# A change to a kernel

A Trainium2 kernel in raw Bass. Each change is traced through the code before it is run; then its result is given, and at the end why.

## The inputs

From the reference program:

~~~python
D_MODEL = 1024
BATCH = 1
SEQ = 512
DEPTH = 2
GRID_W = 64
CTX_LEN = 256
D_MIX = D_MODEL
BRANCH_W = D_MIX // 2
A_HEADS = 8
A_QK = BRANCH_W // (2 * A_HEADS)
A_V = 2 * A_QK
CONV_W = 3
C_HEADS = 8
C_HEAD_DIM = BRANCH_W // C_HEADS
NA_KH = 8
NA_KW = 16
D_GROUPS = 8
D_GROUP_W = BRANCH_W // D_GROUPS
Q_BLOCK = 128
ROPE_BASE = 10000.0
EPS = 1e-6
N_EVEN = (DEPTH + 1) // 2
N_ODD = DEPTH // 2
EVEN_IN = 8 * BRANCH_W
ODD_IN = 6 * BRANCH_W
DEPTH_2 = 1
SSD_HEADS = 8
SSD_HEAD_DIM = 64
SSD_D = SSD_HEADS * SSD_HEAD_DIM
SSD_GROUPS = 2
SSD_STATE = 128
SSD_CONV = 4
SSD_CHUNK = 128
SSD_CONV_DIM = SSD_D + 2 * SSD_GROUPS * SSD_STATE
SSD_COLS = SSD_D + SSD_CONV_DIM + SSD_HEADS
RWKV_HEADS = 8
RWKV_HEAD_DIM = 64
RWKV_D = RWKV_HEADS * RWKV_HEAD_DIM
DECAY_LORA = 64
AAA_LORA = 64
GATE_LORA = 128
RWKV_COLS = 3 * RWKV_D + DECAY_LORA + AAA_LORA + GATE_LORA
RWKV_GN_EPS = 64e-5
D_MIX_2 = SSD_D + RWKV_D
D_IN = SSD_COLS + RWKV_COLS
D_FF = 2816
FFN_CONV = 3
NORM_EPS = 1e-6
def setup_inputs(seed=0):
    out = dict(first_inputs(seed))
    for name, value in second_inputs(seed + 1).items():
        if name != "x":
            out[name + "_2"] = value
    return out
def setup_inputs(seed=0):
    import zlib
    import numpy as np
    out = dict(_drawn_inputs(seed))
    spreads = {}
    factors = {'lam_a': 8.0,
     'rpb_c': 6.343,
     'ssd_conv_b_2': 3.525,
     'ssd_d_2': 3.027,
     'rwkv_w2_2': 8.0,
     'rwkv_a0_2': 4.118,
     'rwkv_k_k_2': 3.667,
     'rwkv_k_a_2': 2.803,
     'rwkv_ln_w_2': 3.634,
     'rwkv_ln_b_2': 8.0,
     'ffn_conv_b_2': 3.793}
    for name, (base, spread) in spreads.items():
        noise = np.random.default_rng([zlib.crc32(name.encode()), seed]).standard_normal(out[name].shape)
        drawn = base * np.exp(spread * noise) if base else spread * noise
        out[name] = __import__('jax').numpy.asarray(drawn.astype(out[name].dtype))
    for name, factor in factors.items():
        out[name] = (out[name] * factor).astype(out[name].dtype)
    return out
~~~

## The kernel

This version passes the check below. Parts that the changes do not touch are left out, as marked.

~~~python
import math
from contextlib import ExitStack
import concourse.bass as bass
import numpy as np
from concourse import mybir
F32 = mybir.dt.float32
F32R = mybir.dt.float32r
ALU = mybir.AluOpType
ACT = mybir.ActivationFunctionType
AX = mybir.AxisListType
P = 128
D = 1024
KD = D // P
S = 512
# ... lines 15 to 19 left out
BW = 512
FT = BW // P
EPS = 1e-6
BANK = 512
A_HEADS = 8
# ... lines 25 to 35 left out
RW_CHUNK = 64
# ... lines 37 to 41 left out
    def __init__(self, eng, sem, base=0):
        self.eng, self.sem, self.base, self.n = eng, sem, base, 0
# ... lines 44 to 50 left out
class Env:
    def at(self, name, shape, dtype, offset):
        return self.nc.alloc_sbuf_tensor_at(name, shape, dtype, offset=offset)
# ... lines 54 to 56 left out
    def chunk_parts(self, name):
        return [self.at(f"{name}_weight_parts{s}", [P, 2, KD, CW], F32R, self.parts_at + s * 8 * KD * CW) for s in range(2)]
# ... lines 59 to 70 left out
def bank(env, b, width=BANK, at=0):
    return env.PS[:, b * BANK + at : b * BANK + at + width]
CW = 256
# ... lines 74 to 76 left out
        self.env, self.prefix, self.offset = env, prefix, offset
# ... lines 78 to 81 left out
class Ring:
    def __init__(self, env, name, source, chunks, parts, ahead=False):
        self.env, self.nc, self.source, self.chunks, self.parts = env, env.nc, source, chunks, parts
        self.hi_done, self.lo_done = env.semaphore(name + "_weights_hi"), env.semaphore(name + "_weights_lo")
# ... lines 86 to 88 left out
        env.raw_count[0] += 16 * ((chunks - 1) // 2)
        env.raw_count[1] += 16 * (chunks // 2 - 1)
# ... lines 91 to 97 left out
    def load_rest(self, sp):
        if self.chunks >= 4:
            with sp.Fori(1, self.chunks // 2) as i:
                for s in range(2):
                    self.load(sp, 2 * i + s, s)
        if self.chunks % 2:
            self.load(sp, self.chunks - 1, 0)
    def prefetch_next(self, sp, following):
        for s in range(2):
            sp.wait_ge(self.lo_done, self.chunks - (self.chunks - 1 - s) % 2)
# ... lines 108 to 120 left out
    def all_lo(self, pool, first=0):
        with pool.Fori(first, self.chunks // 2) as i:
            for s in range(2):
                self.lo(pool, 2 * i + s, s)
        if self.chunks % 2:
            self.lo(pool, self.chunks - 1, 0)
    def transposed(self, s, f, out, tokens, cols=P):
        env = self.env
# ... lines 129 to 137 left out
        env = self.env
# ... lines 139 to 147 left out
def weight_halves(env, name, offsets, order=(0, 1)):
    wide = [env.at(f"{name}_half{i}", [P, 2, KD, BANK], F32R, offset) for i, offset in enumerate(offsets)]
    return wide, [wide[order[c // 2]][:, :, :, c % 2 * CW : (c % 2 + 1) * CW] for c in range(D // CW)]
def split_hi(env, mix, g, t, tok=None):
    tok = env.tok if tok is None else tok
    return env.nc.scalar.copy(tok[:, 0, g * FT : (g + 1) * FT, t * P : (t + 1) * P], mix[g][:, :, t * P : (t + 1) * P])
def split_lo(env, eng, mix, g, t, tok=None):
# ... lines 155 to 158 left out
def stage_out(env, name, streams, mix, ring, wide, next_ring, lead, home_free, junk, first_side=0, split_tiles=1, begun=0):
# ... lines 160 to 165 left out
    sem = lambda n: env.semaphore(f"{name}_{n}")
    mix_hi, mix_lo, product, squared, based, root_ready, gated, added = (
        sem("mix_hi"), sem("mix_lo"), sem("product"), sem("squared"), sem("based"), sem("root"), sem("gated"), sem("added"))
    resquared, reroot, inverse, scaled, turned, affine_done, hi_done, lo_done, step = (
        sem("resquared"), sem("reroot"), sem("inverse"), sem("scaled"), sem("turned"), sem("affine"), sem("hi_done"), sem("lo_done"),
        sem("step"))
# ... lines 172 to 182 left out
    with nc.Block() as block:
        @block.sync
        def _(sp):
            for s in range(2):
                sp.wait_ge(ring.lo_done, ring.chunks - 1 + s)
                sp.dma_start(env.raw[s][:], next_ring.source[s]).then_inc(env.raw_in[s], 16)
        @block.gpsimd
        def _(pool):
            for c in range(2, ring.chunks):
# ... lines 192 to 195 left out
        def _(act):
# ... lines 197 to 199 left out
            def square(i, h):
                if done[i, h] > 1:
                    act.wait_ge(squared, done[i, h] - 1)
                act.wait_ge(product, done[i, h])
# ... lines 204 to 229 left out
            for i in range(0, tiles, 2):
                if i == tiles - 2:
                    for s in range(2):
                        next_ring.hi(act, 0, s, home_free and (product, home_free))
# ... lines 234 to 247 left out
        def _(pe):
            def multiply(i, h, turned_tile=None):
# ... lines 250 to 264 left out
                m.then_inc(product, 1)
# ... lines 266 to 291 left out
        def _(dve):
# ... lines 293 to 325 left out
            for i in range(0, tiles, 2):
# ... lines 327 to 329 left out
                affine(i)
                if i < tiles - 2:
                    lo(i)
                invert(i + 1)
                affine(i + 1)
                if i == tiles - 2:
# ... lines 336 to 342 stand in the diff
        for j in range(4):
            m = env.nc.tensor.matmul(
                env.PS[32 * j : 32 * (j + 1), b * BANK + at : b * BANK + at + MW], cond[:, k, :], slot[:, k, j * MW : (j + 1) * MW],
                start=k == 0, stop=k == KD - 1)
    return m
def mod_columns(env, b, mod_row, chunks):
    halves = env.ident[:].rearrange("p (k x) -> p k x", x=2 * 32)
    for i, n in enumerate(chunks):
        for h in range(2):
            out = env.PS[h * MW : (h + 1) * MW, b * BANK + 4 * i : b * BANK + 4 * (i + 1)].rearrange("p (k r) -> p k r", r=2)
            m = env.nc.tensor.matmul(out, mod_row[:, n * MW : (n + 1) * MW], halves[:, :, 32 * h : 32 * h + 2], start=True, stop=True)
# ... lines 354 to 362 left out
def load_even_head(eng, head, parts, stack, arrived, which=(0, 1)):
    r = head % (P // A_QK)
    rows = slice(r * A_QK, (r + 1) * A_QK)
    for part in which:
        for j, z in ((0, 2 * part), (1, part), (0, 2 * part + 1), (1, part + 2)):
            source = parts[part][j]
            source = source[rows, 0::2, :] if source.shape[1] == FT else source[rows]
            eng.dma_start(stack[head % 2][z * A_QK : (z + 1) * A_QK, j].bitcast(F32), source.bitcast(F32)).then_inc(arrived[head % 2], 16)
def stage_even_mixer(env, ring, out_ring, wide, pT, vN, taps, homes, mix):
    nc, A = env.nc, env.A
    EARLY, TILES = 2 * EVEN_EARLY, 2 * (EVEN_EARLY + EVEN_LATE)
    GROUP = P // A_QK
    UNITS = A_HEADS * NT
    PAIRS, HEAD_PAIRS = UNITS // 2, NT // 2
    LED = 3
    SPLITS = 15, 16, 17, 18
    SQUARES = 40, 42, 44, 49
    with ExitStack() as ctx:
        sem = lambda n: env.semaphore("even_" + n)
        sb = lambda n, shape: ctx.enter_context(nc.sbuf_tensor("mixer_" + n, shape, F32))
        front = Region(env, "front", homes["turned"])
        cond, npre = front("cond", [P, KD, 32]), front("npre", [P, 2, KD, 2])
        lam, lam_t, lam_s, ss = front("lam", [P, 4, A_QK]), front("lam_t", [P, A_QK]), front("lam_s", [P, 2]), front("ss", [P, NT])
        slot_bytes = 4 * KD * CW
        slot_homes = [env.tok_at + s * slot_bytes for s in range(4)] + [env.parts_at + (2 + s) * slot_bytes for s in range(2)]
        slot_homes += [homes["head_hi"], homes["pT"] + 8 * NT * D]
        slots = [nc.alloc_sbuf_tensor_at(f"front_w{n}", [P, KD, CW], F32, offset=at) for n, at in enumerate(slot_homes)]
        flat = pT[:].rearrange("p n t -> p (n t)")
# ... lines 391 to 397 stand in the diff
        tables = env.at("front_tables", [P, 2, S], F32, homes["gate2"])
        swapped = [env.at(f"front_swapped{j}", [P, S], F32, homes["gates"] + 4 * S * j) for j in range(2)]
        exchange = env.at("front_exchange", [P, P], F32, homes["gates"] + 8 * S)
        conv = pT[:, E_Q * FT, :]
        stack = [env.at(f"da_stack{h}", [P, 2, 2, ST], F32R, homes[("x", "gate2")[h]]) for h in range(2)]
        ex_one = env.at("da_exp_one", [P, ST], F32, homes["x"] + 16 * ST)
        ex_zero = [env.at(f"da_exp_zero{b}", [P, ST], F32, homes["gates"] + 4 * ST * b) for b in range(2)]
        atT = [env.at(f"da_turned{b}", [P, ST], F32, homes["turned"] + 4 * ST * b) for b in range(2)]
        head_hi = [env.at(f"da_head_hi{j}", [P, 2, ST], F32R, homes["head_hi"] + 8 * ST * j) for j in range(2)]
        head_lo = [env.at(f"da_head_lo{j}", [P, FT, ST], F32R, homes["pT"] + 4 * (E_Q + j) * FT * ST) for j in range(2)]
        small = Region(env, "da", homes["x"] + 20 * ST)
# ... lines 409 to 411 left out
        head_sq = env.at("da_squares", [P, FT, ST], F32, homes["head_hi"])
        root = env.at("da_root", [P, P], F32, homes["turned"])
        head_mean = env.at("da_head_mean", [P, 64], F32, homes["turned"] + 4 * ST)
# ... lines 415 to 418 left out
        w_in = [sem(f"w_mod_in{n}") for n in range(MOD_FIRST)]
        mod_ready, mod_added, cols_ready, affine = sem("mod_ready"), sem("mod_added"), sem("cols_ready"), sem("affine")
        lam_dot, lam_exp, step = sem("lam_dot"), sem("lam_exp"), sem("step")
        squares, mean_ready, root_ready, inverse_ready, scaled, scaled_c, turned_in, raw_even, raw_odd = (
            sem("squares"), sem("mean"), sem("root"), sem("inverse"), sem("scaled"), sem("scaled_c"), sem("turned_in"), sem("raw_even"),
            sem("raw_odd"))
        normed_x, normed_c_even, normed_c_odd = sem("normed_x"), sem("normed_c_even"), sem("normed_c_odd")
# ... lines 426 to 432 stand in the diff
        stacked, scores_ready = env.even_stacked, [sem(f"scores{m}") for m in range(2)]
        max_ready, exp_done, combined, turned = [sem(f"max{m}") for m in range(2)], [sem(f"exp{m}") for m in range(2)], sem("combined"), sem("turned")
        turned_out, pv_ready, o_out, unit_step = sem("turned_out"), sem("pv"), sem("o_out"), sem("unit_step")
        squared, mean_made, bias_made, o_mean, o_root, inverted, spread_ready, o_normed, mixed_hi, x_back = (
            sem("squared"), sem("mean_made"), sem("bias_made"), sem("o_mean"), sem("o_root"), sem("inverted"), sem("spread"), sem("o_normed"),
            sem("mixed_hi"), sem("x_back"))
# ... lines 439 to 443 left out
        x_bank = lambda n: bank(env, 6 if n >= EARLY else (6, 5)[n % 2])
        c_bank = lambda n: bank(env, 7 if n >= EARLY else (7, 4)[n % 2], L)
        v_bank = lambda n: bank(env, 6 + n % 2, CW)
        vjobs = [(s, t) for s in range(2) for t in range(NT)]
        V_LED = len(vjobs) - LED - 1
# ... lines 449 to 452 left out
        second_parts = lambda part, f: ring.parts[1][:, part, :, f * P : (f + 1) * P]
        job_part = lambda j, part: env.tok[:, part, jobs[j][1], job_cols(j)]
        home = lambda n: (E_Q, E_K, E_G, E_G, E_Z, E_Z, E_G)[n // FT] * FT + n % FT
        product = lambda n: n // FT in (3, 5)
        copies = lambda n: sum(not product(i) for i in range(n))
# ... lines 458 to 464 stand in the diff
        sum_column = lambda hh, qt: hh // 2 * 16 + 2 * qt + hh % 2
        spread_banks, gate_banks = (4, 0, 2, 4), (0, 4, 2)
        score = lambda m, n: env.PS[:, 2 * m * BANK : 2 * m * BANK + n]
        def x_made(eng, n):
            eng.wait_ge(*((tile_ready, n + 1) if n < EARLY else (x_ready, n - EARLY + 1)))
        def c_made(eng, n):
            eng.wait_ge(*((tile_ready, n + 1) if n < EARLY else (c_ready, n - EARLY + 1)))
# ... lines 472 to 474 left out
        with nc.Block() as block:
            @block.sync
            def _(sp):
                def weights(c):
                    sp.dma_start(env.raw[c % 2][:], A["w_in_even"][c]).then_inc(env.raw_in[c % 2], 16)
                def head(h):
                    if h >= 2:
                        sp.wait_ge(scores_ready[1], NT * (h - 1))
                    if h == GROUP:
                        sp.wait_ge(head_lo_done, 8)
                    lo = [head_lo[j][:, h // GROUP :: 2, :] for j in range(2)]
                    load_even_head(sp, h, [[head_hi[j][:] for j in range(2)], lo], stack, stacked)
                sp.dma_start(cond[:], A["cond"]).then_inc(cond_in, 16)
                sp.dma_start(env.X[:], A["x"].rearrange("(t p) d -> p t d", p=P)).then_inc(x_in, 16)
                sp.dma_start(env.CX[:], A["ctx"].rearrange("(t p) d -> p t d", p=P)).then_inc(c_in, 16)
                for n in range(MOD_FIRST):
                    if n == 3:
                        weights(0)
                    sp.dma_start(slots[n][:], A["w_mod"][n]).then_inc(w_in[n], 16)
                weights(1)
                sp.dma_start(tables[:], A["rope"]).then_inc(tables_in, 16)
                sp.dma_start(exchange[:], A["rope_swap"]).then_inc(tables_in, 16)
                sp.wait_ge(scaled, TX)
                sp.wait_ge(scaled_c, TC)
                for c in range(2, EVEN_EARLY + 4):
                    sp.wait_ge(ring.lo_done, c - 1)
# ... lines 501 to 529 stand in the diff
                for g, l in ((2, 1), (0, 0)):
                    sp.dma_start(env.gate[g], A["norm_post"][l].partition_broadcast(P)).then_inc(gates_in, 16)
                sp.dma_start(env.X[:], A["x"].rearrange("(t p) d -> p t d", p=P)).then_inc(x_back, 16)
                sp.dma_start(env.CX[:], A["ctx"].rearrange("(t p) d -> p t d", p=P)).then_inc(x_back, 16)
                out_ring.load_rest(sp)
                sp.wait_ge(x_back, 32)
            @block.gpsimd
            def _(pool):
# ... lines 538 to 548 left out
                for c in range(2, ring.chunks):
# ... lines 550 to 552 left out
                for t in range(EVEN_BEGUN):
# ... lines 554 to 556 left out
            def _(pe):
# ... lines 558 to 633 left out
                def spread(f):
                    if f == 0:
                        pe.wait_ge(inverted, 1)
                    elif f == 1:
                        pe.wait_ge(rows_read, 1)
# ... lines 639 to 647 left out
                def begin_out(i):
# ... lines 649 to 652 left out
                    else:
                        pe.wait_ge(rows_read, 3)
# ... lines 655 to 658 left out
                def gate_row(i):
# ... lines 660 to 664 left out
                    mod_rows(env, gate_banks[i], gate_rows, (4, 0, 0)[i], (0, 1, 0)[i]).then_inc(rows_ready, 1)
                def mod(n):
# ... lines 667 to 669 left out
                    mod_product(env, n % 2, cond, slots[n]).then_inc(mod_ready, 1)
# ... lines 671 to 685 left out
                def token_lo(k, f):
                    pe.wait_ge(lo_x, k + 1)
                    pe.wait_ge(lo_c, k + 1)
                    for out, (a, b) in ((x_bank(f), (0, S)), (c_bank(f), (S, ST))):
                        m = nc.tensor.matmul(
                            out, ring.parts[0][:, 0, k, f * P : (f + 1) * P], env.tok[:, 1, k, a:b], start=False, stop=k == KD - 1)
# ... lines 692 to 701 stand in the diff
                mod(1)
                columns(0)
                mod(2)
                columns(1)
                for j in range(KD):
                    turn_in(j)
# ... lines 708 to 740 left out
                late_mod(0)
                exchanged(0)
                for n in range(2, EARLY):
                    s, f = n // 2 % 2, n % 2
                    if f == 0:
                        pe.wait_ge(ring.lo_done, chunk(n) + 1)
                    if n == 2:
                        pe.wait_ge(first_half_lo, 1)
                    pe.wait_ge(x_out, n - 1)
                    if product(n - 2):
                        pe.wait_ge(c_multiplied, products(n - 1))
# ... lines 752 to 758 stand in the diff
                    if t == 0:
                        pe.wait_ge(ring.lo_done, EVEN_EARLY + s + 1)
                    if n == 0:
                        pe.wait_ge(x_out, EARLY - 1)
                    elif n == 1:
                        pe.wait_ge(c_multiplied, products(EARLY - 1))
                    else:
# ... lines 766 to 773 stand in the diff
                    if n == V_LED:
                        pe.wait_ge(late_affine, 2)
                        pe.wait_ge(x_out, EARLY)
                        pe.wait_ge(c_multiplied, products(EARLY))
                    if V_LED <= n < V_LED + LED:
                        for h in (2 * (n - V_LED), 2 * (n - V_LED) + 1):
                            half_step(h)
                half = 2 * LED
                for n in range(EARLY, TILES):
                    s, f = n // 2 % 2, n % 2
                    if f == 0:
                        pe.wait_ge(ring.lo_done, chunk(n) + 1)
                    if n == EARLY:
# ... lines 787 to 789 left out
                    for c, out, tokens, ready in ((0, x_bank(n), slice(0, S), x_ready), (1, c_bank(n), slice(S, ST), c_ready)):
                        if c and n == EARLY:
                            pe.wait_ge(v_out, len(vjobs))
                        elif c and product(n - 1):
                            pe.wait_ge(c_multiplied, products(n))
                        elif c:
                            pe.wait_ge(c_copied, copies(n))
                        for k in range(KD):
                            for i, (wp, tp) in enumerate(PASSES):
# ... lines 799 to 803 left out
                                work = (n - EARLY) * (X_WORK + C_WORK) + c * X_WORK + (2 - c) * (3 * k + i + 1)
                                if half < 2 * (UNITS + 2) and half <= issued(work):
# ... lines 806 to 818 left out
                for i in range(EVEN_BEGUN):
                    begin_out(i)
            @block.scalar
            def _(act):
# ... lines 823 to 833 left out
                nc.scalar.activation(cond[:], cond[:], ACT.Silu).then_inc(cond_ready, 1)
# ... lines 835 to 859 left out
                for q in range(KD // 2):
                    act.wait_ge(affine, MOD_FIRST // 2 + 1 + q)
# ... lines 862 to 868 left out
                def copied(n):
# ... lines 870 to 872 left out
                    nc.scalar.copy(pT[:, home(n), S:ST], c_bank(n)).then_inc(c_copied, 1)
# ... lines 874 to 876 left out
                def head_split(n, late):
                    j, m = divmod(n, 2)
                    nc.scalar.activation(
                        head_hi[j][:, m, :], pT[:, (E_Q + j) * FT + 2 * m + late, :], ACT.Copy, scale=(A_QK**-0.5, 1.0)[j]).then_inc(head_hi_done, 1)
# ... lines 881 to 926 left out
                for n in range(EARLY):
                    if not product(n):
                        copied(n)
                    if n == 3 * FT - 1:
                        act.wait_ge(x_out, n + 1)
                        act.wait_ge(c_copied, copies(n + 1))
                        gated(0, FT)
# ... lines 934 to 940 stand in the diff
                            head_split(i, 0)
                nc.scalar.activation(warm[:], env.eps[:], ACT.Exp)
                ring.hi(act, EVEN_EARLY // 2 + 1, 0, (v_ready, NT))
                for u in range(LED):
                    unit_steps(u)
                ring.hi(act, EVEN_EARLY // 2 + 1, 1, (v_ready, 2 * NT))
                for u in range(LED, UNITS + 2):
# ... lines 948 to 953 left out
                            act.wait_ge(stacked[1], 16 * 8 * 2)
                        head_split(SPLITS.index(u), 1)
                    for n in range(EARLY, TILES):
                        if u == c_after(n):
                            if not product(n):
                                copied(n)
# ... lines 960 to 966 stand in the diff
                            if f:
                                act.wait_ge(conv_step, 5 * f)
                            else:
                                act.wait_ge(stacked[1], 16 * 8 * 2)
                                act.wait_ge(stacked[0], 16 * 8 * 2)
# ... lines 972 to 978 left out
                act.wait_ge(x_ready, TILES - EARLY)
                for t in range(EVEN_BEGUN):
                    split_hi(env, mix, 1, t, env.out_tok).then_inc(mixed_hi, 1)
                for n, a in ((TILES - 2, 0), (TILES - 1, FT - 1)):
# ... lines 983 to 985 left out
                    act.wait_ge(c_copied, copies(n + 1))
                    gated(a, FT - 1 if a == 0 else FT)
            @block.vector
            def _(dve):
# ... lines 990 to 994 left out
                def affines(l, b, done):
                    cols = bank(env, b, 4 * MOD_FIRST).rearrange("p (j k r) -> p j k r", j=2, k=KD)
# ... lines 997 to 1001 left out
                def affine_part(n):
# ... lines 1003 to 1005 left out
                    if n < MOD_FIRST // 2:
# ... lines 1007 to 1065 left out
                for q in range(KD // 2):
                    dve.wait_ge(affine, MOD_FIRST // 2 + 1 + q)
# ... lines 1068 to 1079 left out
                def late_sum(n):
                    dve.wait_ge(late_ready, n + 1)
                    added(MOD_FIRST + n, n % 2).then_inc(late_added, 1)
# ... lines 1083 to 1089 left out
                def x_evacuated(n):
# ... lines 1091 to 1094 left out
                    if product(n):
# ... lines 1096 to 1098 left out
                def c_evacuated(n):
                    tile = pT[:, home(n), S:ST]
                    c_made(dve, n)
                    if n // FT == 5:
                        dve.wait_ge(c_copied, copies(n - FT + 1))
                    nc.vector.tensor_tensor(tile, c_bank(n), tile, ALU.mult).then_inc(c_multiplied, 1)
# ... lines 1105 to 1120 left out
                def head_rest(n, late):
                    j, m = divmod(n, 2)
                    dve.wait_ge(head_hi_done, n + 1 + 4 * late)
                    nc.vector.scalar_tensor_tensor(
                        head_lo[j][:, 2 * m + late, :], pT[:, (E_Q + j) * FT + 2 * m + late, :], (A_QK**-0.5, 1.0)[j], head_hi[j][:, m, :].bitcast(F32),
# ... lines 1126 to 1142 left out
                def gate_row(i):
                    g, source = ((2, 2), (1, 0), (0, 0))[i]
                    dve.wait_ge(gates_in, 16 * 2)
                    dve.wait_ge(rows_ready, 3 if i else 1)
                    rows = env.PS[:, gate_banks[i] * BANK : (gate_banks[i] + 2) * BANK]
                    nc.vector.tensor_tensor(env.gate[g], rows, env.gate[source], ALU.mult).then_inc(rows_read, 1)
                def unit_steps(u):
                    if u < UNITS:
                        maximum(u, 0)
                    if 1 <= u <= UNITS:
                        combine(u - 1)
                    if u < UNITS:
                        maximum(u, 1)
                for n in range(EARLY):
# ... lines 1157 to 1176 stand in the diff
                for u in range(LED, UNITS + 1):
                    unit_steps(u)
                    if u - 1 in SPLITS:
                        head_rest(SPLITS.index(u - 1), 1)
                    for n in range(EARLY, TILES):
                        if u == x_after(n):
                            x_evacuated(n)
                        if u == c_after(n) and product(n):
                            c_evacuated(n)
                        for piece in range(3):
                            if u == c_after(n) + 2 + piece and n // FT == 5:
# ... lines 1188 to 1217 left out
def layer_even(env):
    nc, A = env.nc, env.A
    with ExitStack() as layer:
# ... lines 1221 to 1224 left out
        ring = Ring(env, "even", A["w_in_even"], 8 * BW // CW, env.operands("even", ST), ahead=True)
        homes = dict(env.even_homes, pT=pT_at, head_hi=nc.sbuf_base)
        sb(layer, "head_hi_home", [P, 4 * ST])
        homes["turned"] = nc.sbuf_base
        sb(layer, "turned_home", [P, 2 * ST])
        taps = sb(layer, "taps", [P, FT, 3])
        wide, chunks = weight_halves(env, "out0", (env.parts_at, pT_at + E_Q * group), (1, 0))
        out_ring = Ring(env, "out0", A["w_out"][0], D // CW, chunks, ahead=True)
        env.out_tok = env.at("out0_token_parts", [P, 2, KD, ST], F32R, env.tok_at)
        mix = [pT[:, g * FT : (g + 1) * FT, :] for g in (E_G, E_Z)]
        stage_even_mixer(env, ring, out_ring, wide, pT, vN, taps, homes, mix)
        env.tok = env.out_tok
        env.ring = Ring(env, "odd", A["w_in_odd"], sum(ODD_CHUNKS) + 4, env.chunk_parts("odd"), ahead=True)
        norm = lambda r: (env.gain[:, 1, :, r], env.shift[:, 1, :, r])
        stage_out(
            env, "out0", [(env.X, TX, 0, env.gate[0], *norm(0)), (env.CX, TC, TX, env.gate[1], *norm(1))],
            mix, out_ring, wide, env.ring, (1, S), 2 * NT - 2, pT[:, E_O * FT : (E_O + 1) * FT, :].rearrange("p f t -> p (f t)"), 1,
            EVEN_BEGUN, EVEN_BEGUN)
O_Q, O_GN, O_GD = range(3)
ODD_CHUNKS = 6, 2
def stage_odd_proj(env, ring, pT, kT, vN, uN, tables):
    nc = env.nc
    ONLY_X, KEYS = ODD_CHUNKS
    with ExitStack() as ctx:
        sem = lambda name: env.semaphore("odd_" + name)
# ... lines 1250 to 1254 left out
        with nc.Block() as block:
# ... lines 1256 to 1266 left out
            def _(pe):
# ... lines 1268 to 1285 left out
                for n, (c, _, t) in enumerate(jobs):
# ... lines 1287 to 1292 left out
                    ring.natural(c % 2, t, bank(env, n % 4, CW)).then_inc(n_ready, 1)
# ... lines 1294 to 1304 left out
            def _(dve):
# ... lines 1306 to 1313 left out
                for n, (c, dst, t) in enumerate(jobs):
                    dve.wait_ge(n_ready, n + 1)
                    nc.vector.tensor_copy(dst[:, t, (c % 2) * CW : (c % 2 + 1) * CW], bank(env, n % 4, CW)).then_inc(n_out, 1)
# ... lines 1317 to 1328 left out
    nc, A = env.nc, env.A
    q_parts, k_parts = parts
    with ExitStack() as ctx:
        sem = lambda name: env.semaphore("ff_" + name)
        token_ready, token_out, feat_ready, mixed, gated, scaled = (
            sem("token"), sem("token_out"), sem("feature"), sem("mixed"), sem("gated"), sem("scaled"))
        hi_done, lo_done = sem("hi_done"), sem("lo_done")
# ... lines 1336 to 1396 left out
def stage_neighbourhood(env, pT, kT, vN, parts, stacks, bias, scored, ring, mix):
    nc, A = env.nc, env.A
# ... lines 1399 to 1401 left out
    with ExitStack() as ctx:
        sem = lambda name: env.semaphore("na_" + name)
# ... lines 1404 to 1417 left out
        with nc.Block() as block:
            @block.sync
            def _(sp):
                sp.wait_ge(ring.lo_done, 2)
                for p in range(1, HALF_HEADS):
                    if p >= 2:
                        sp.wait_ge(scores_ready, 2 * TX * (p - 1))
                    for head in (2 * p, 2 * p + 1):
                        load_keys(sp, head, p, parts[1], stacks[p % 2][1], arrived(p))
                        load_queries(sp, head, p, parts[0], stacks[p % 2][0], arrived(p))
# ... lines 1428 to 1436 left out
            def _(pe):
# ... lines 1438 to 1459 left out
                def weigh(n):
# ... lines 1461 to 1464 left out
                    for j in range(NT):
                        for h in range(2):
                            head = head_of(2 * n + h)
                            r = nc.tensor.matmul(
                                env.PS[h * C_HD : (h + 1) * C_HD, at : at + P], vN[:, j, head * C_HD : (head + 1) * C_HD],
# ... lines 1470 to 1560 left out
def layer_odd(env):
    nc, A = env.nc, env.A
    with ExitStack() as layer:
# ... lines 1564 to 1584 left out
        wide, chunks = weight_halves(env, "out1", (weights_at, kT_at))
        ring = Ring(env, "out1", A["w_out"][1], D // CW, chunks, ahead=True)
# ... lines 1587 to 1592 left out
        env.ring = Ring(env, "sec", A["w_in_2"], sum(SECOND_CHUNKS), env.chunk_parts("sec2"), ahead=True)
# ... lines 1594 to 1604 left out
def stage_second(env, ring, pT, mix, pT_at, rest_at, early, dt_consts, loads):
    nc, A, C2 = env.nc, env.A, env.C2
    order = [T_LO, T_GL, *range(T_K, T_K + FT), *range(T_R, T_R + FT), *range(T_V, T_V + FT)]
    CONV, Z = 8, 2 * TX
    with ExitStack() as ctx:
        sem = lambda name: env.semaphore("sec_" + name)
# ... lines 1611 to 1642 left out
        with nc.Block() as block:
            @block.sync
            def _(sp):
# ... lines 1646 to 1651 left out
                for c in range(3, ring.chunks):
# ... lines 1653 to 1657 left out
            def _(pool):
# ... lines 1659 to 1666 left out
                for c in range(2, ring.chunks):
# ... lines 1668 to 1671 left out
            def _(pe):
# ... lines 1673 to 1768 left out
                for n in range(Z):
# ... lines 1770 to 1773 left out
                    ring.natural(c % 2, n % TX, bank(env, spot(CONV + n), CW)).then_inc(z_ready, 1)
# ... lines 1775 to 1780 left out
            def _(act):
# ... lines 1782 to 1791 left out
                def silu(n):
                    h, t = n // TX, n % TX
                    act.wait_ge(z_ready, n + 1)
                    nc.scalar.activation(
                        mix[:, 2 * h : 2 * h + 2, tok(t)], bank(env, spot(CONV + n), CW).rearrange("p (f x) -> p f x", x=P), ACT.Silu).then_inc(z_out, 1)
# ... lines 1797 to 1849 left out
                for r in range(RW_TILES):
                    c = 8 + r // 2
                    if r % 2 and c < ring.chunks:
# ... lines 1853 to 1970 left out
def head_sums(env, out, src, f):
    nc, C2 = env.nc, env.C2
    for j in range(TX):
        m = nc.tensor.matmul(
            out[32 * j : 32 * (j + 1), :], C2["head"][:, f, :], src[:, j * P : (j + 1) * P], start=f == 0, stop=f == FT - 1)
# ... lines 1976 to 1983 left out
    banks = env.PS[:, first_bank * BANK : (first_bank + TX) * BANK].rearrange("p (j x) -> p j x", x=BANK)
# ... lines 1985 to 1987 left out
def stage_rwkv_features(env, pT, W, G, quarter):
    nc, C2 = env.nc, env.C2
    with ExitStack() as ctx:
        sem = lambda name: env.semaphore("rwf_" + name)
# ... lines 1992 to 2007 left out
        chunks = lambda x: x.rearrange("p f (c j) -> p (f c) j", j=RW_CHUNK)
        ends = lambda: W["end"][:].rearrange("p f c -> p (f c)").unsqueeze(2).to_broadcast([P, FT * CHUNKS, RW_CHUNK])
        with nc.Block() as block:
# ... lines 2011 to 2092 left out
            def _(dve):
# ... lines 2094 to 2121 left out
                nc.vector.tensor_scalar(chunks(k)[:, :, 0:1], chunks(kkn)[:, :, 0:1], -1.0, None, ALU.mult).then_inc(a_ready, 1)
                dve.wait_ge(step, st.n)
                dve.wait_ge(b_ready, 1)
                nc.vector.tensor_tensor(chunks(ended_b), chunks(bT), ends(), ALU.mult).then_inc(ended, 1)
                nc.vector.tensor_tensor(kT, kT, inv, ALU.mult).then_inc(k_ready, 1)
                dve.wait_ge(k_ready, 1)
                nc.vector.tensor_tensor(chunks(ended_k), chunks(kT), ends(), ALU.mult).then_inc(ended, 1)
# ... lines 2129 to 2155 left out
def stage_out_rest(env, x, gate, gain, mix, ring, wide, next_ring, junk):
    nc = env.nc
    sem = lambda n: env.semaphore(f"out2_{n}")
    mix_hi, mix_lo, product, squared, based, root_ready, gated, added = (
        sem("mix_hi"), sem("mix_lo"), sem("product"), sem("squared"), sem("based"), sem("root"), sem("gated"), sem("added"))
    resquared, reroot, inverse, scaled, turned, affine_done, hi_done, lo_done, step = (
        sem("resquared"), sem("reroot"), sem("inverse"), sem("scaled"), sem("turned"), sem("affine"), sem("hi_done"), sem("lo_done"),
        sem("step"))
# ... lines 2164 to 2171 left out
    with nc.Block() as block:
        @block.sync
        def _(sp):
            for s in range(2):
                sp.wait_ge(ring.lo_done, ring.chunks - 1 + s)
                sp.dma_start(env.raw[s][:], next_ring.source[s]).then_inc(env.raw_in[s], 16)
        @block.gpsimd
        def _(pool):
            pool.wait_ge(mix_lo, TX)
            for c in range(2, ring.chunks):
# ... lines 2182 to 2185 left out
        def _(act):
            def square(i, h):
# ... lines 2188 to 2190 left out
                act.wait_ge(product, n)
# ... lines 2192 to 2213 left out
            for s in range(2):
                next_ring.hi(act, 0, s, (product, TX))
# ... lines 2216 to 2226 left out
        def _(pe):
# ... lines 2228 to 2232 left out
            for i in range(TX):
# ... lines 2234 to 2238 left out
                m.then_inc(product, 1)
            pe.wait_ge(ring.lo_done, ring.chunks)
            for i in range(TX):
# ... lines 2242 to 2247 left out
                m.then_inc(product, 1)
# ... lines 2249 to 2313 left out
def stage_rwkv_core(env, pT, W, G, mixed, y, ring, wide):
    nc, C2 = env.nc, env.C2
    PAIRS = 2 * TX
    with ExitStack() as ctx:
        sem = lambda name: env.semaphore("rwc_" + name)
        product, masked = sem("product"), sem("masked")
# ... lines 2320 to 2348 left out
        with nc.Block() as block:
            @block.tensor
            def _(pe):
                for p in range(PAIRS):
# ... lines 2353 to 2364 left out
                    m.then_inc(product, 1)
# ... lines 2366 to 2478 left out
            def _(pool):
                ends = W["end"][:].rearrange("p f c -> p (f c)").unsqueeze(2).to_broadcast([P, FT * CHUNKS, HD])
                diagonal = pT[:, T_K : T_K + FT, :].rearrange("p f (c l) -> p (f c) l", l=HD)
                pool.wait_ge(product, PAIRS)
# ... lines 2483 to 2533 left out
            def _(dve):
                for p in range(PAIRS):
                    t, q = p // 2, p % 2
                    dve.wait_ge(product, p + 1)
# ... lines 2538 to 2588 left out
def stage_rwkv_post(env, pT, W, G, y, mixed, ring, wide):
    nc, C2 = env.nc, env.C2
    old = env.retired(ring)
    with ExitStack() as ctx:
        sem = lambda name: env.semaphore("rwp_" + name)
# ... lines 2594 to 2596 left out
        with nc.Block() as block:
            @block.tensor
            def _(pe):
                for j in range(TX):
                    if j == TX - 1:
                        pe.wait_ge(squared, 1)
                    for f in range(FT):
                        m = nc.tensor.matmul(
                            bank(env, 0, P)[32 * j : 32 * (j + 1), :], C2["head"][:, f, :], squares_of(G)[:, f, j * P : (j + 1) * P],
# ... lines 2606 to 2651 left out
def stage_ffn_up(env, ring, down_ring, fT, yb, taps, conv_b):
    nc, A = env.nc, env.A
    with ExitStack() as ctx:
        sem = lambda name: env.semaphore("ffu_" + name)
        ready, based, conv_done, gated, product_done, hi_done, lo_done, step = (
            sem("ready"), sem("based"), sem("conv"), sem("gated"), sem("product"), sem("f_hi"), sem("f_lo"), sem("step"))
# ... lines 2658 to 2740 left out
def down_tile(env, ring, fT, c, t, by_half=False):
# ... lines 2742 to 2752 left out
    nc, A = env.nc, env.A
    with ExitStack() as ctx:
        sem = lambda name: env.semaphore("ffd_" + name)
# ... lines 2756 to 2835 left out
SHAPES2 = {
    "upto": [P, P], "ones": [P, P], "centre": [P, P], "reset": [P, S], "masks": [P, 5, HD], "level": [P, LEVELS, HD], "eye": [P, HD],
    "head": [P, FT, 32], "spread": [P, FT, P],
# ... lines 2839 to 2842 left out
def layer_second(env):
    nc, A = env.nc, env.A
    with ExitStack() as block2:
        top = nc.sbuf_base
        with ExitStack() as mixers:
# ... lines 2848 to 2858 left out
            EARLY, DT = ("mu", "ssd_taps", "ssd_conv_b"), ("a_log", "upto", "dt_bias", "ones")
            loads = const(["ssd_d", "ssd_norm"]) + const(n for n in env.C2 if n not in EARLY + DT + ("ssd_d", "ssd_norm"))
            loads += [(taps[:], A["ffn_taps"]), (conv_b[:], A["ffn_conv_b"])]
            loads += [(post_mix[:], A["post_mix"].partition_broadcast(P)), (post_ffn[:], A["post_ffn"].partition_broadcast(P))]
            stage_second(env, env.ring, pT, mix, pT_at, mix_at + 4 * FT * S, const(EARLY), const(DT), loads)
            region = Region(env, "rw", env.tok_at)
            G, g = region("chunks", [P, 9, TX, BW]), region("g", [P, FT, S])
# ... lines 2866 to 2870 left out
            wide, chunks = weight_halves(env, "out2", (env.tok_at + 8 * KD * S, pT_at))
            ring = Ring(env, "out2", A["w_out_2"], D // CW, chunks, ahead=True)
# ... lines 2873 to 2880 left out
        down = A["ffn_down"].rearrange("c p r n -> c p (r n)").rearrange("c p (k n) -> c p k n", n=CW)
# ... lines 2882 to 2884 left out
def build_program(nc, A, out):
    env = Env()
    env.nc, env.A = nc, A
    env.stage_semaphores = []
    with ExitStack() as ctx:
        sb = lambda name, shape: ctx.enter_context(nc.sbuf_tensor(name, shape, F32))
        env.PS = ctx.enter_context(nc.psum_tensor("banks", [P, 8 * BANK], F32))
        x_at = -(-nc.sbuf_base // 32) * 32
        env.X = sb("resid_x", [P, TX, D])
        env.ident = sb("identity", [P, P])
        env.gain = sb("gain", [P, 2, KD, 2])
        env.shift = sb("shift", [P, 2, KD, 2])
        env.neg_lam = sb("neg_lam", [P, 1])
        env.subln = sb("subln_col", [P, 1])
        env.eps = sb("eps", [P, 1])
        env.pre2, env.pre_ffn = sb("pre_mix", [P, KD]), sb("pre_ffn", [P, KD])
        env.raw_at = nc.sbuf_base
        env.raw = [sb(f"weight_chunk{s}", [P, KD, CW]) for s in range(2)]
        env.raw_in = [ctx.enter_context(nc.semaphore(f"weight_chunk_in{s}")) for s in range(2)]
        env.raw_count = [0, 0]
        env.even_stacked = [ctx.enter_context(nc.semaphore(f"even_stacked{s}")) for s in range(2)]
        env.bias_in = ctx.enter_context(nc.semaphore("na_bias_in"))
        env.odd_stacked = [ctx.enter_context(nc.semaphore(f"odd_stacked{s}")) for s in range(2)]
        env.tok_at = nc.sbuf_base
        sb("operand_home", [P, 2 * KD * ST + 4 * KD * CW])
        env.parts_at = env.tok_at + 8 * KD * ST
# ... lines 2911 to 2922 left out
        env.store = store
# ... lines 2924 to 2928 left out
def chunked(w, width=CW):
    K, N = w.shape
    return np.ascontiguousarray(w.reshape(K // P, P, N // width, width).transpose(2, 1, 0, 3))
# ... lines 2932 to 2948 left out
    at = 2 * np.pi * (np.outer(t, t) % S) / S
# ... lines 2950 to 2963 left out
    both = np.concatenate([laid[:, :, 1 : BIAS_SLOTS + 1], laid[:, :, 0:BIAS_SLOTS]])
    return np.ascontiguousarray(both.reshape(P, C_HEADS, BIAS_SLOTS * GRID_W))
def second_constants():
# ... lines 2967 to 2971 left out
    c = {
# ... lines 2973 to 2975 left out
        "head": owner[:, :, None] == h, "spread": (p % 32)[:, None, None] == owner.T[None],
    }
    return {k: np.ascontiguousarray(v, np.float32) for k, v in c.items()}
def second_arrays(I):
# ... lines 2980 to 2983 left out
    a["w_in_2"] = chunked(np.concatenate([xbc, z, w_lo, a_lo, g_lo, k, r, v], 1))
    a["w_dt"] = chunked(dt, SSD_HEADS)[0]
# ... lines 2986 to 2998 left out
    a["w_out_2"] = chunked(I["w_out_2"][0])[[2, 3, 0, 1]]
# ... lines 3000 to 3002 left out
    a["ffn_up"] = chunked(up)
# ... lines 3004 to 3007 left out
def host_arrays(I):
    a = {}
    a["x"], a["ctx"] = I["x"][0], I["ctx"][0]
    cond = np.zeros((P, KD, 32), np.float32)
    cond[:, :, 0:2] = np.stack([I["c"][0], I["c_ctx"]], -1).reshape(KD, P, 2).transpose(1, 0, 2)
    a["cond"] = cond
    a["w_mod"] = np.concatenate([chunked(I["w_mod"][l]) for l in range(2)])
# ... lines 3015 to 3018 left out
    a["norm_post"] = I["norm_post"]
    a["lam_a"] = I["lam_a"][0]
    a["ident"] = np.eye(P, dtype=np.float32)
    a["subln"] = np.ascontiguousarray(np.tile(I["subln_a"][0], 2)[:, None])
    halves = lambda branches: [2 * b + h for b in branches for h in range(BW // CW)]
# ... lines 3024 to 3030 stand in the diff
    a["w_in_odd"] = chunked(I["w_in_odd"][0])[halves([0, 3, 5, 1, 2, 4])]
    a["dft_t"], a["dft_f"] = dft_constants()
    a |= second_arrays(I)
    a["na_bias"] = window_bias(I["rpb_c"][0])
    return a
# ... lines 3036 to 3041 left out
    A = {k[3:]: nc.dram_tensor(k, v.shape, mybir.dt.from_np(v.dtype), kind="ExternalInput").ap() for k, v in arrays.items()}
# ... lines 3043 to 3046 left out
~~~

## The check

Each version is built for the chip and then run in the instruction-level simulator with its race detector on. The run must end, and the outputs must be finite and agree with the reference within bounds. A version can fail by a data race, a semaphore race, a deadlock, NaN or inf, wrong values, a read of memory that it has not written, or a refusal by the build. The simulator fills memory that was never written with NaN and refuses most reads of bytes that still belong to an earlier tile.

## Change 1, to the kernel above

~~~diff
--- before.py
+++ after.py
@@ -336,7 +336,7 @@
                     lo(i)
                 lo(i + 1)
 E_Z, E_G, E_O, E_Q, E_K = range(5)
-EVEN_EARLY, EVEN_LATE, EVEN_BEGUN = 8, 6, 2
+EVEN_EARLY, EVEN_LATE, EVEN_BEGUN = 6, 8, 2
 MOD_FIRST, MOD_LATE, MW = 8, 16, CW // 4
 def mod_product(env, b, cond, slot, at=0):
     for k in range(KD):
@@ -391,7 +391,8 @@
         xs = flat[:, 0 : NT * D].rearrange("p (t d) -> p t d", d=D)
         turned_x = flat[:, NT * D : 2 * NT * D].rearrange("p (k t) -> p k t", t=ST)
         xs_turned = flat[:, 0 : NT * D].rearrange("p (k t) -> p k t", t=ST)
-        late = env.at("front_late", [P, KD, CW], F32, homes["x"])
+        late = [env.at(f"front_late{s}", [P, KD, CW], F32, homes["x"] + s * slot_bytes) for s in range(2)]
+        lates = lambda n: range(max(2 * n - 3, 0), min(2 * n - 1, MOD_LATE))
         v_flat = vN[:].rearrange("p t c -> p (t c)")
         mod_row, bmod = v_flat[:, 0 : 24 * MW], v_flat[:, 24 * MW : 48 * MW]
         gate_rows = env.at("front_gate_rows", [P, 8 * MW], F32, homes["gates"] + 8 * ST)
@@ -426,7 +427,7 @@
         hi_done, lo_x, lo_c, first_half_hi, first_half_lo = (
             sem("hi_done"), sem("lo_x"), sem("lo_c"), sem("first_half_hi"), sem("first_half_lo"))
         late_in, late_ready, late_added, late_cols, late_affine, rows_ready, rows_read = (
-            sem("late_in"), sem("late_ready"), sem("late_added"), sem("late_cols"), sem("late_affine"), sem("rows_ready"), sem("rows_read"))
+            [sem(f"late_in{s}") for s in range(2)], sem("late_ready"), sem("late_added"), sem("late_cols"), sem("late_affine"), sem("rows_ready"), sem("rows_read"))
         tile_ready, x_out, c_copied, c_multiplied, silu_done, v_ready, v_out = (
             sem("tile_ready"), sem("x_out"), sem("c_copied"), sem("c_multiplied"), sem("silu_done"), sem("v_ready"), sem("v_out"))
         x_ready, c_ready = sem("x_ready"), sem("c_ready")
@@ -458,7 +459,7 @@
         products = lambda n: sum(product(i) for i in range(n))
         chunk = lambda n: n // 2 + (2 if n >= EARLY else 0)
         X_WORK, C_WORK = 6 * KD, 3 * KD
-        issued = lambda work: 2 * LED - 1 + work * 2 // 17
+        issued = lambda work: 2 * LED - 1 + work * 2 // 23
         x_after = lambda n: (issued((n - EARLY) * (X_WORK + C_WORK) + X_WORK) - 1) // 2
         c_after = lambda n: (issued((n - EARLY + 1) * (X_WORK + C_WORK)) - 1) // 2
         T0, O0 = 4 * BANK, 5 * BANK + L
@@ -501,29 +502,21 @@
                     if c == 3:
                         sp.wait_ge(first_half_lo, 1)
                     weights(c)
-                    for p in (2 * c - 4, 2 * c - 3):
-                        if p < MOD_LATE:
-                            if p:
-                                sp.wait_ge(late_ready, p)
-                            sp.dma_start(late[:], A["w_mod"][MOD_FIRST + p]).then_inc(late_in, 16)
+                    for p in range(4 * (c - 2), min(4 * (c - 1), MOD_LATE)):
+                        if p >= 2:
+                            sp.wait_ge(late_ready, p - 1)
+                        sp.dma_start(late[p % 2][:], A["w_mod"][MOD_FIRST + p]).then_inc(late_in[p % 2], 16)
                 sp.wait_ge(late_ready, MOD_LATE)
                 sp.wait_ge(head_lo_done, 4)
                 sp.wait_ge(rope_done, 2 * FT)
                 head(0)
                 head(1)
-                for c in (12, 13):
+                for c in range(EVEN_EARLY + 4, ring.chunks):
                     sp.wait_ge(ring.lo_done, c - 1)
                     weights(c)
-                head(2)
-                head(3)
-                sp.wait_ge(ring.lo_done, 13)
-                weights(14)
-                head(4)
-                head(5)
-                sp.wait_ge(ring.lo_done, 14)
-                weights(15)
-                head(6)
-                head(7)
+                    if c >= EVEN_EARLY + 5:
+                        head(c - EVEN_EARLY - 3)
+                head(A_HEADS - 1)
                 ring.prefetch_next(sp, out_ring)
                 sp.wait_ge(combined, UNITS)
                 sp.wait_ge(turned, UNITS)
@@ -692,10 +685,10 @@
                     if k == KD - 1:
                         m.then_inc(tile_ready, 1)
                 def late_mod(n):
-                    pe.wait_ge(late_in, 16 * (n + 1))
+                    pe.wait_ge(late_in[n % 2], 16 * (n // 2 + 1))
                     if n >= 2:
                         pe.wait_ge(late_added, n - 1)
-                    mod_product(env, n % 2, cond, late).then_inc(late_ready, 1)
+                    mod_product(env, n % 2, cond, late[n % 2]).then_inc(late_ready, 1)
                 pe.wait_ge(cond_ready, 1)
                 pe.wait_ge(small_in, SMALL)
                 mod(0)
@@ -752,7 +745,8 @@
                     else:
                         pe.wait_ge(c_copied, copies(n - 1))
                     ring.transposed(s, f, (x_bank(n), c_bank(n)), ((0, S), (S, ST))).then_inc(tile_ready, 1)
-                    late_mod(n - 1)
+                    for p in lates(n):
+                        late_mod(p)
                     if n <= 2 * FT:
                         exchanged(n - 1)
                 for n, (s, t) in enumerate(vjobs):
@@ -766,8 +760,6 @@
                         pe.wait_ge(v_out, n - 1)
                     ring.natural(s, t, v_bank(n)).then_inc(v_ready, 1)
                     if n == 0:
-                        late_mod(MOD_LATE - 1)
-                    if n == 1:
                         pe.wait_ge(late_added, MOD_LATE)
                         pe.wait_ge(rope_done, 2 * FT)
                         mod_columns(env, 2, mod_row, range(12, 20)).then_inc(late_cols, 1)
@@ -934,7 +926,7 @@
                     if n % 2:
                         c = n // 2 + 2
                         ring.hi(act, c // 2, c % 2, (tile_ready, n + 1))
-                    if n == EARLY - 3:
+                    if n == EARLY - 2:
                         act.wait_ge(rope_done, 2 * FT)
                         act.wait_ge(c_copied, 2 * FT)
                         for i in range(4):
@@ -960,7 +952,7 @@
                             if n % 2 and chunk(n) + 2 < ring.chunks:
                                 c = chunk(n) + 2
                                 ring.hi(act, c // 2, c % 2, (c_ready, n - EARLY + 1))
-                        if u == c_after(n) + 1 and product(n):
+                        if u == c_after(n) + 1 and n // FT == 5:
                             f = n % FT
                             act.wait_ge(c_multiplied, products(n + 1))
                             act.wait_ge(x_out, n + 1)
@@ -1157,20 +1149,18 @@
                     x_evacuated(n)
                     if product(n):
                         c_evacuated(n)
-                    if n:
-                        late_sum(n - 1)
+                    for p in lates(n) if n else ():
+                        late_sum(p)
                     if 2 <= n < 2 * FT + 2:
                         roped(n - 2)
                     if n >= EARLY - 2:
                         for i in (2 * (n - EARLY + 2), 2 * (n - EARLY + 2) + 1):
                             head_rest(i, 0)
                 for n, (s, t) in enumerate(vjobs):
-                    if n == 2:
+                    if n == 1:
                         dve.wait_ge(late_cols, 1)
                         affines(1, 2, late_affine)
                     dve.wait_ge(v_ready, n + 1)
-                    if n == 0:
-                        late_sum(MOD_LATE - 1)
                     nc.vector.tensor_copy(vN[:, t, s * CW : (s + 1) * CW], v_bank(n)).then_inc(v_out, 1)
                     if V_LED <= n < V_LED + LED:
                         unit_steps(n - V_LED)
@@ -3024,7 +3014,7 @@
     w = I["w_in_even"][0].copy()
     maps = w[:, 0 : 2 * BW].reshape(D, 2, A_HEADS * A_QK // P, P // A_QK, 2, A_QK)
     w[:, 0 : 2 * BW] = maps.transpose(0, 1, 4, 2, 3, 5).reshape(D, 2 * BW)
-    a["w_in_even"] = chunked(w)[halves([0, 1, 7, 4, 2, 6, 5, 3])]
+    a["w_in_even"] = chunked(w)[halves([0, 1, 7, 2, 4, 6, 5, 3])]
     a["rope"], a["rope_swap"] = rope_constants()
     a["conv_b"] = np.ascontiguousarray(I["conv_b"][0].reshape(3, FT, P).transpose(2, 1, 0))
     a["w_out"] = np.stack([chunked(I["w_out"][0])[[2, 3, 0, 1]], chunked(I["w_out"][1])])
~~~

### Trace

1. The diff, hunk by hunk.
- EVEN_EARLY/EVEN_LATE become 6/8, so EARLY goes from 16 to 12 and TILES stays 28.
- `late` becomes two 8192-byte slots at homes["x"]; `lates(n)` is new.
- `late_in` becomes two semaphores.
- `issued` divides by 23 instead of 17.
- sync: four late loads per chunk for c=2..5, and a new head/weight interleave.
- tensor: `late_mod` indexes slots; several per tile; `mod_columns` moves to vjob 0 (bank 2).
- scalar: head splits at n == EARLY-2; the conv step is limited to n//FT == 5.
- vector: `late_sum` follows `lates`; affines move to vjob 1.
- host: weight order swaps branches 2 and 4.

2. Does the weight order match the tile order? Chunks 0-5 hold branches 0, 1, 7 (tiles 0-11). Chunks 6, 7 hold branch 2, the V weights, and vjobs wait `EVEN_EARLY + s + 1` = 7 and 8. `chunk(12)` = 8 starts branch 4, the product group 3, then 6, 5, 3. `home` and `product` agree. Act's `EVEN_EARLY // 2 + 1` = 4 names chunks 8 and 9. Consistent.

3. Do the late loads cover everything? lates(1)={0}, lates(2)={1,2}, lates(5)={7,8}, lates(8)={13,14}, lates(9)={15}, and 10, 11 are empty. That is 16 in all. PE issues late_mod(0) separately and the rest from n=2; the vector engine starts at n=1. They match.

4. Are the two slots and semaphores safe? Load p waits `late_ready, p - 1`, so product p-2, the last reader of slot p%2, is done. PE waits `late_in[n % 2]` at 16*(n//2+1): p=0 gives 16, p=2 gives 32, p=15 gives 128. Only one load per semaphore is in flight, which the Trainium skill's DMA page asks for. Banks 0/1 are guarded by `late_added, n - 1`. Closed.

5. Can those loads stall sync? At c=2, p=3 needs late_ready 2, made at tile 2 from chunk 1, loaded already. At c=3, p=7 needs 6, made at tile 4, which uses chunk 2. At c=5, p=15 needs 14, made at tile 8, which uses chunk 4, loaded at c=4. No cycle.

6. What does the wider late area overlap? 16384 bytes from homes["x"] cover stack[0] (12288), ex_one (to 15360) and the start of `small`. Loads follow `scaled, TX`; heads follow `late_ready, MOD_LATE`. Act's and the vector engine's unit work follows tile 11, and PE finished late_mod(15) before that. The contents of `small` are left out, as is even_homes.

7. Heads and late chunks. c_after gives 5, 8, 11, 14 for tiles 12-15, 30, 33, 36, 39 for 20-23, and 48, 52 for 26, 27. With the old divisor the last two were 48 and 52 as well, so the tails are unchanged. Act needs chunk 12 at u=20; sync issues it at c=12 after lo_done 11 (chunk 10, u=8) and head 2 (scores 6). The split at u=15 needs head 3, which needs scores 12. Head 4 needs scores 18 and head_lo_done 8 (vector u=19), and act wants chunk 14 at u=33. All come in time.

8. The conv pieces now end at u = c_after(20)+4 = 34, and act for tile 21 waits `conv_step, 5` at u = 34. The vector engine at 34 needs act's exp of unit 33 and PE's scores of unit 34. PE issues half 69 inside tile 22's x part (work 736), whose chunk 13 is loaded early. No cycle shows in the printed lines.

9. mod_columns at vjob 0 reads mod_row columns 768..1280. The vector copy at n=0 writes vN columns 0..256; at n=1 it first waits `late_cols`. Closed.

10. Which waits name EARLY but were left alone? In vjobs: `if n == 0: pe.wait_ge(x_out, EARLY - 1)`, `elif n == 1: pe.wait_ge(c_multiplied, products(EARLY - 1))`, otherwise `v_out, n - 1`. Job 1 writes v_bank(1) = bank 7. The last early tile there is n = EARLY-2 = 10: c_bank(10) = (7,4)[0] = 7.
With EARLY = 16 that tile was 14, a product, and products(15) = 3 covered its multiply. Now tile 10 is in group 2, not a product. Its bank is read by act: `nc.scalar.copy(pT[:, home(n), S:ST], c_bank(n)).then_inc(c_copied, 1)`. And products(11) = 0, so the wait passes at once.

11. Does something else order act's copied(10) before PE's natural(1)?
- x_out 11 comes from the vector engine's x_evacuated(10), which precedes its head_rest(0) wait on act.
- Tile 11 on PE waits c_copied copies(10) = 10, which ends at tile 9.
- lo_done 7 is chunk 6, whose hi part act issues at n=9, before copied(10).
- late_added 16 and rope_done 8 come from vector iteration 9.
- tile_ready runs the wrong way.
From n=2, v_out 1 implies the vector engine passed head_rest, which waited head_hi_done from act after copied(10). That is one job too late. So natural(1) may write bank 7 while act is reading it, or before. The Trainium skill's PSUM page calls simultaneous TensorE write and ScalarE access of one bank and quadrant a collision, and the engines order nothing without a semaphore.

12. The same slip at n == V_LED: products(12) = 0, for tile 11's c in bank 4. There act's copied(11) precedes its hi of chunk 7, PE waited lo_done 8 at job 6, and ScalarE is strict FIFO. That one closes. For late tiles, c at n=12 waits v_out 12, and n=13 waits products(13) = 1; both sound.

13. Act's moved split at n=10 waits rope_done 8 (vector n=9), and the vector's head_rest at n=10 and 11 follows act n=10. No cycle.

14. Weighing: the loads, heads, columns and late sums hold. The single fault is PE's write of bank 7 in vjob 1 against act's copy of tile 10's context half, left unordered because a stale wait counts products where copies are now due. If the copy runs late in time, values would also be wrong, but the missing order exists on every schedule. A race report is forecast.

Verdict before the run: it fails with a data race (chance of passing: 6 in 100).

### Result

The version failed with a data race.

~~~text
PsumBankConflict: PSUM bank conflict (core 0): PE WRITE(banks) and the earlier Activation READ(banks) both use PSUM bank 7, partitions 0-31, and nothing orders them: the earlier instruction is Activation instruction #66 and engine PE is only synchronized with Activation instructions through #65.
Prior Instruction I-4213 : ACT TensorCopy wait:S[even_tile_ready]>=11 out=[dt.float32@even_pT_set+5120:[[15360, 128], [1, 256]]] in=[dt.float32@banks_set+3584:[[4096, 128], [1, 256]]]  update:S[even_c_copied]++1
Current Instruction I-1968 :  PE Matmult wait:S[even_c_multiplied]>=0 out=[dt.float32@banks_set+3584:[[4096, 128], [1, 256]]] in=[dt.float32r@even_weight_parts0_50_set:[[4096, 128], [1, 256]], dt.float32r@even_token_parts_49_set+128:[[12288, 128], [1, 128]]] start_tensor_calc=True stop_tensor_calc=False tile_size=(128, 128) tile_position=(0, 0) 
~~~

## Trying a fix

Steps 10 and 11 found it: I-4213's tile_ready>=11 marks it as copied(10), and I-1968's c_multiplied>=0 is products(11) in vjob 1, writing bank 7. PE must count c_copied there. Step 12's V_LED wait has the same stale count and is mended too.

~~~diff
--- before.py
+++ after.py
@@ -756,5 +756,5 @@
                         pe.wait_ge(x_out, EARLY - 1)
                     elif n == 1:
-                        pe.wait_ge(c_multiplied, products(EARLY - 1))
+                        pe.wait_ge(c_copied, copies(EARLY - 1))
                     else:
                         pe.wait_ge(v_out, n - 1)
@@ -767,5 +767,5 @@
                         pe.wait_ge(late_affine, 2)
                         pe.wait_ge(x_out, EARLY)
-                        pe.wait_ge(c_multiplied, products(EARLY))
+                        pe.wait_ge(c_copied, copies(EARLY))
                     if V_LED <= n < V_LED + LED:
                         for h in (2 * (n - V_LED), 2 * (n - V_LED) + 1):
~~~

copies(11) = 11 is reached when copied(10) ends, so bank 7 is free before natural(1); copies(12) = 12 covers tile 11 in bank 4 before the scores. Act reaches both copies on earlier tiles and rope_done 8, which need no V job, so no cycle arises. The remaining risk is a second fault in left-out lines, likely in `small` or the later conv and gate waits. Chance of passing: 85 in 100.

The patched version passed the check.

The run confirms that waiting for 11 copies at vjob 1 cures the fault: PE now starts that write after the last reader of its bank. The change stays whole; only the overlap of vjob 1 with that copy goes. The two hunks were not tested apart. The V_LED wait stands after vjob 1 on PE, so it cannot order the reported write, and by step 12 it may add no order. The forecast's left-out conflicts in `small` or the later waits did not appear. The patched version was not run on a chip.

## Why change 1 failed

A read and another engine's write of one PSUM bank and quadrant must be ordered: the message applies that rule, and the Trainium skill's PSUM page gives its ground. In the passing kernel EARLY was 16: the last early tile in that bank was 14, a product that the vector engine multiplies, and products(15) = 3 covered it. On a chip an overlap brings `PSUM_COLLISION` and wrong reads.

The trace in hindsight. Steps 10 and 11 decided it, and the message bears out the finding of step 11 that no other wait orders that copy before the write. Step 12 asked the same of bank 4 and tile 11, and closed it through lo_done 8; that rests on the left-out body of `lo` likely waiting for act's hi part. No run shows that wait failing alone. Step 6 left `small` and even_homes open; the run of the patched version met no fault there.

To carry over. When a change moves a loop boundary or reorders tiles, recompute for every wait named by that boundary which engine now makes the last access to the reused bank, and see that this wait, or another ordering before the next engine's access, follows it. A wait whose target becomes 0 orders nothing.
